# A change to a kernel

A Trainium2 kernel in raw Bass. Each change is traced through the code before it is run; then its result is given, and at the end why.

## The inputs

From the reference program:

~~~python
D_MODEL = 1024
BATCH = 1
SEQ = 256
DEPTH = 2
N_EVEN = (DEPTH + 1) // 2
N_ODD = DEPTH // 2
EPS = 1e-6
GRID_W = 64
MEM_LEN = 256
MEM_HEADS = 4
MEM_HEAD_DIM = 64
MEM_WIDTH = MEM_HEADS * MEM_HEAD_DIM
NA_HEADS = 12
NA_HEAD_DIM = 64
NA_WIDTH = NA_HEADS * NA_HEAD_DIM
NA_WIN_ROWS = 8
NA_WIN_COLS = 16
NA_QBLOCK = 16
NA_BAND = 32
GLA_HEADS = 4
GLA_DK = 96
GLA_DV = 192
GLA_KW = GLA_HEADS * GLA_DK
GLA_VW = GLA_HEADS * GLA_DV
GLA_GATE_RANK = 16
GLA_GATE_NORM = 16.0
GLA_CHUNK = 64
D_FF = 2816
N_EXPERTS = 8
TOP_K = 2
D_FF_EXPERT = 3584
MOE_BLOCK = 256
MIX_WIDTH = NA_WIDTH + MEM_WIDTH
EVEN_IN = 3 * NA_WIDTH + MEM_WIDTH
ODD_IN = 2 * GLA_KW + 2 * GLA_VW + 2 * GLA_GATE_RANK + MEM_WIDTH
kernel_name = "hybrid_natten_gla_moe_encoder"
_drawn_inputs = setup_inputs
def setup_inputs(seed: int = 0) -> dict:
    key = jax.random.key(seed)
    ks = iter(jax.random.split(key, 32))
    D = D_MODEL
    def nrm(shape, scale):
        return scale * jax.random.normal(next(ks), shape, jnp.float32)
    def gain(shape):
        return 1.0 + nrm(shape, 0.02)
    return {
        "x": nrm((BATCH, SEQ, D), 1.0),
        "mem": nrm((BATCH, MEM_LEN, D), 1.0),
        "even_norm1": gain((N_EVEN, D)),
        "even_w_in": nrm((N_EVEN, D, EVEN_IN), D ** -0.5),
        "even_rpb": nrm((N_EVEN, NA_HEADS, 2 * NA_WIN_ROWS - 1, 2 * NA_WIN_COLS - 1), 0.2),
        "even_w_out": nrm((N_EVEN, MIX_WIDTH, D), MIX_WIDTH ** -0.5),
        "even_norm2": gain((N_EVEN, D)),
        "even_w_gate": nrm((N_EVEN, D, D_FF), D ** -0.5),
        "even_w_up": nrm((N_EVEN, D, D_FF), D ** -0.5),
        "even_w_down": nrm((N_EVEN, D_FF, D), D_FF ** -0.5),
        "odd_norm1": gain((N_ODD, D)),
        "odd_w_in": nrm((N_ODD, D, ODD_IN), D ** -0.5),
        "odd_w_gk_fwd": nrm((N_ODD, GLA_GATE_RANK, GLA_KW), GLA_GATE_RANK ** -0.5),
        "odd_b_gk_fwd": nrm((N_ODD, GLA_KW), 0.1),
        "odd_w_gk_bwd": nrm((N_ODD, GLA_GATE_RANK, GLA_KW), GLA_GATE_RANK ** -0.5),
        "odd_b_gk_bwd": nrm((N_ODD, GLA_KW), 0.1),
        "odd_g_norm": gain((N_ODD, GLA_DV)),
        "odd_w_out": nrm((N_ODD, MIX_WIDTH, D), MIX_WIDTH ** -0.5),
        "odd_norm2": gain((N_ODD, D)),
        "odd_w_router": nrm((N_ODD, D, N_EXPERTS), D ** -0.5),
        "odd_w_gate": nrm((N_ODD, N_EXPERTS, D, D_FF_EXPERT), D ** -0.5),
        "odd_w_up": nrm((N_ODD, N_EXPERTS, D, D_FF_EXPERT), D ** -0.5),
        "odd_w_down": nrm((N_ODD, N_EXPERTS, D_FF_EXPERT, D), D_FF_EXPERT ** -0.5),
        "mem_norm": gain((D,)),
        "w_mem_kv": nrm((D, 2 * MEM_WIDTH), D ** -0.5),
        "final_norm": gain((D,)),
    }
def setup_inputs(seed=0):
    import zlib
    import numpy as np
    out = dict(_drawn_inputs(seed))
    spreads = {}
    factors = {'even_norm1': 2.964,
     'odd_b_gk_fwd': 17.678,
     'mem_norm': 8.0,
     'final_norm': 21.973,
     'even_norm2': 5.982,
     'odd_w_gk_fwd': 7.024,
     'odd_w_gk_bwd': 8.0,
     'odd_b_gk_bwd': 8.0,
     'odd_g_norm': 59.508,
     'odd_norm2': 8.0,
     'odd_norm1': 2.762}
    for name, (base, spread) in spreads.items():
        noise = np.random.default_rng([zlib.crc32(name.encode()), seed]).standard_normal(out[name].shape)
        drawn = base * np.exp(spread * noise) if base else spread * noise
        out[name] = __import__('jax').numpy.asarray(drawn.astype(out[name].dtype))
    for name, factor in factors.items():
        out[name] = (out[name] * factor).astype(out[name].dtype)
    return out
~~~

## The kernel

This version passes the check below. Parts that the changes do not touch are left out, as marked.

~~~python
from contextlib import ExitStack
import concourse.bass as bass
from concourse import mybir
ALU = mybir.AluOpType
ACT = mybir.ActivationFunctionType
F32 = mybir.dt.float32
F32R = mybir.dt.float32r
I32 = mybir.dt.int32
U32 = mybir.dt.uint32
AX_X = mybir.AxisListType.X
P = 128
D = 1024
T = 256
TT = T // P
KD = D // P
# ... lines 16 to 25 left out
KW, VW = GH * DK, GH * DV
# ... lines 27 to 34 left out
CUT = 3
# ... lines 36 to 38 left out
FC = 512
# ... lines 40 to 62 left out
BY_TOKEN = [(t, n) for t in range(TT) for n in range(2)]
# ... lines 64 to 74 left out
    (a, i, _), (b, k, _) = found
# ... lines 76 to 124 left out
def build(nc, col, tables, shifts, x, mem, gains, rpb, gate_aug, g_norm, router, mem_kv, even_in, even_out,
          even_gate, even_up, even_down, odd_in, odd_out, exp_gate, exp_up, exp_down, out):
    with ExitStack() as ctx:
        def sb(name, shape, dt=F32):
            return ctx.enter_context(nc.sbuf_tensor(name, shape, dt))
        def sem(name):
            return ctx.enter_context(nc.semaphore(name))
        ps = ctx.enter_context(nc.psum_tensor("ps", [P, 8, 512], F32))
# ... lines 133 to 136 left out
        xn = sb("xn", [P, TT, D])
        xt_both = sb("xt_both", [P, KD, 2 * T], F32R)
        xt_hi, xt_lo = xt_both[:, :, 0:T], xt_both[:, :, T:2 * T]
        hT_hi = sb("hT_hi", [P, 2, 512], F32R)
        hT_lo = sb("hT_lo", [P, 2, 512], F32R)
        gain = sb("gain", [P, D])
# ... lines 143 to 147 left out
        rstd = sb("rstd", [P, 6 * TT])
        gain_of = sb("gain_of", [P, 5 * KD])
# ... lines 150 to 220 left out
        xn_flat = xn[:].rearrange("p t d -> p (t d)")
# ... lines 222 to 227 left out
        pick = take(TT * P).rearrange("p (t s) -> p t s", t=TT)
# ... lines 229 to 234 left out
        gx_hi, gx_lo = xt_hi[:, :, 0:P], xt_lo[:, :, 0:P]
        y_rows = arena[:, r_at + D:r_at + 2 * D]
        row_pick = xt_both[:, 0:TT, P:2 * P]
        y_hi, y_lo = xt_both[:, 2:4, :], xt_both[:, 4:6, :]
# ... lines 239 to 245 left out
                at += HALF * halves
            return pieces
        def cum_ps(d):
            return ps[0:DK, 6 - 2 * d:8 - 2 * d, :].rearrange("p b (n c) -> p (b n) c", c=CH)
        def mixed(pair, p):
            return pair[0][:, p, :] if p < 4 else pair[1][:, (p - 4) // 2, T * (p % 2):T * (p % 2 + 1)]
        def turn_ps(i, b):
            return ps[:, b + 2 if i == 2 else b, :]
        def out0_ps(c, t):
            return ps[:, (0, 1, 6, 7)[2 * c + t], :]
        def o_ps(i, t):
            return ps[:, 6 + i % 2, DV * t:DV * (t + 1)]
        def turned_ps(bank, tokens):
            return ps[:, bank, :].rearrange("p (k t) -> p k t", k=2)[:, :, tokens]
        def out_ps(first_bank, c, t):
            return ps[:, 4 + (first_bank + 2 * c + t) % 4, :]
        top[0] = r_at
        def by_expert():
            return take(TT * E).rearrange("p (t e) -> p t e", t=TT)
        h_turned = arena[:, 0:KD * T].rearrange("p (k t) -> p k t", k=KD)
        r_logit, r_cand, r_rest, r_mask, r_past, r_place = (by_expert() for _ in range(6))
# ... lines 267 to 270 left out
        r_m1, r_m2, r_idx, r_gap, r_gap_exp, r_w1 = (take(TT) for _ in range(6))
# ... lines 272 to 279 left out
        landed = [sem(f"landed_{r}") for r in range(RAW)]
        moe_land = [sem(f"moe_land_{q}") for q in range(MOE_SEMS)]
        hi_ready, lo_ready, slot_done = sem("hi_ready"), sem("lo_ready"), sem("slot_done")
        tables_in, rpb_in, mem_in, x_in, gain_in, gains_in, early_in = (
            sem("tables_in"), sem("rpb_in"), sem("mem_in"), sem("x_in"), sem("gain_in"), sem("gains_in"), sem("early_in"))
        gnorm_in, router_in, gate_w_in, stored = (
            sem("gnorm_in"), sem("router_in"), sem("gate_w_in"), sem("stored"))
        half_ready, zT_ones, at_zeroed = sem("half_ready"), sem("zT_ones"), sem("at_zeroed")
        sumsq_ready, eps_added, rstd_ready, gains_turned, gains_ready = (
            sem("sumsq_ready"), sem("eps_added"), sem("rstd_ready"), sem("gains_turned"), sem("gains_ready"))
        xn_ready = [sem(f"xn_ready_{t}") for t in range(TT)]
        turned, xt_hi_ready, xt_lo_ready = sem("turned"), sem("xt_hi_ready"), sem("xt_lo_ready")
        kv_copied_a, kv_copied_v = sem("kv_copied_a"), sem("kv_copied_v")
        rp_zeroed, rp_parts, bias_mm, bias_ready = sem("rp_zeroed"), sem("rp_parts"), sem("bias_mm"), sem("bias_ready")
        in0_copied_a, in0_copied_v = sem("in0_copied_a"), sem("in0_copied_v")
        scores_done, scores_max, probs_exp, probs_ready, probs_turned, probsT_ready, heads_done = (
            sem("scores_done"), sem("scores_max"), sem("probs_exp"), sem("probs_ready"),
            sem("probs_turned"), sem("probsT_ready"), sem("heads_done"))
        root_spread, root_kept, ff_scaled = sem("root_spread"), sem("root_kept"), sem("ff_scaled")
        mix_hi, mix_lo, out_bank, out_added = sem("mix_hi"), sem("mix_lo"), sem("out_bank"), sem("out_added")
        ff_rest, ff_sum, ff_silu, ff_hid, ff_hi, ff_lo, ff_bank, ff_added = (
            sem("ff_rest"), sem("ff_sum"), sem("ff_silu"), sem("ff_hid"), sem("ff_hi"), sem("ff_lo"), sem("ff_bank"), sem("ff_added"))
        in1_copied_a, in1_copied_v = sem("in1_copied_a"), sem("in1_copied_v")
        root1_spread, root1_kept, rstd2_ready, qm1_ready = (
            sem("root1_spread"), sem("root1_kept"), sem("rstd2_ready"), sem("qm1_ready"))
        gk_zeroed, zT_ready, gate_done, gate_abs, gate_exp, gate_ln, gate_ready = (
            sem("gk_zeroed"), sem("zT_ready"), sem("gate_done"), sem("gate_abs"), sem("gate_exp"),
            sem("gate_ln"), sem("gate_ready"))
        cum_done, blast_ready, decay_ready, exps_done, diff_ready, qk_ready = (
            sem("cum_done"), sem("blast_ready"), sem("decay_ready"),
# ... lines 310 to 315 stand in the diff
        sgn_ready, o_turned = sem("sgn_ready"), sem("o_turned")
        rt_ready, h_turns, h_copied_a, h_copied_v = (
            sem("rt_ready"), sem("h_turns"), sem("h_copied_a"), sem("h_copied_v"))
        dve_own = sem("dve_own")
        logits_done, gap_ready, gap_exp, masks_ready, ranks_done, units_ready = (
            sem("logits_done"), sem("gap_ready"), sem("gap_exp"), sem("masks_ready"),
            sem("ranks_done"), sem("units_ready"))
        silu_ready, hid_ready, hid_turned, hT_hi_ready, hT_lo_ready = (
            sem("silu_ready"), sem("hid_ready"), sem("hid_turned"), sem("hT_hi_ready"), sem("hT_lo_ready"))
        pick_ready, gathered, gx_hi_ready, gx_lo_ready = (
            sem("pick_ready"), sem("gathered"), sem("gx_hi_ready"), sem("gx_lo_ready"))
        slots_cleared, row_ids_in, slots_ready, slots_kept, slots_in = (
            sem("slots_cleared"), sem("row_ids_in"), sem("slots_ready"), sem("slots_kept"), sem("slots_in"))
        y_half, y_ready, slot_known, h_kept, pool_turn2 = (
            sem("y_half"), sem("y_ready"), sem("slot_known"), sem("h_kept"), sem("pool_turn2"))
        pool_turn, rows_kept, rows_known, rows_in = (
            sem("pool_turn"), sem("rows_kept"), sem("rows_known"), sem("rows_in"))
        y_hi_ready, y_lo_ready, y_spread, h_summed = (
            sem("y_hi_ready"), sem("y_lo_ready"), sem("y_spread"), sem("h_summed"))
        h_back = [sem(f"h_back_{t}") for t in range(TT)]
# ... lines 336 to 338 left out
        def _(sp):
            def put(n, src):
                if n >= RAW:
                    sp.wait_ge(lo_ready, n - RAW + 1)
                k, width = src.shape[1], src.shape[2]
                sp.dma_start(raw[:, n % RAW, 0:k * width].rearrange("p (k n) -> p k n", k=k),
                             src).then_inc(landed[n % RAW], 16)
# ... lines 346 to 348 left out
            def next_gain(i):
                sp.dma_start(gain[:], gains[i:i + 1, :].partition_broadcast(P)).then_inc(gain_in, 16)
            sp.dma_start(mem_sb, mem.rearrange("(t p) d -> p t d", p=P)).then_inc(mem_in, 16)
            sp.dma_start(cst[:, 0:EARLY], tables[:, 0:EARLY]).then_inc(early_in, 16)
            sp.dma_start(gain_rows, gains[0:5, :].rearrange("g (k p) -> (g k) p", p=P)).then_inc(gains_in, 16)
            put(0, mem_kv.rearrange(kp, p=P)[:, 0:4, :])
            sp.dma_start(h[:], x.rearrange("(t p) d -> p t d", p=P)).then_inc(x_in, 16)
            put(1, mem_kv.rearrange(kp, p=P)[:, 4:8, :])
            sp.dma_start(shift, shifts).then_inc(rpb_in, 16)
            sp.wait_ge(rp_zeroed, 1)
            for q in range(0, P, 32):
                sp.dma_start(rp_a[q:q + RPB_C], rpb).then_inc(rpb_in, 16)
            halves(S_IN0, even_in, 512 * IN0_BLOCKS[0], 512)
            sp.dma_start(cst[:, EARLY:], tables[:, EARLY:]).then_inc(tables_in, 16)
            sp.dma_start(rt_sb[:], router.rearrange(kp, p=P)).then_inc(router_in, 16)
            at_unused, at_ids = col["unused"][0], col["row_ids"][0]
            sp.dma_start(slots_by_unit, tables[:, at_unused:at_unused + 2 * UCOLS].rearrange("p (u w) -> p u w", w=2)
                         ).then_inc(slots_cleared, 16)
            sp.dma_start(slot_pair[:].rearrange("p j t w -> p (j t w)"), tables[:, at_ids:at_ids + 4 * TT]
                         ).then_inc(row_ids_in, 16)
            sp.dma_start(gnb, g_norm.partition_broadcast(P)).then_inc(gnorm_in, 16)
# ... lines 370 to 374 left out
            for c in range(FF_N + 1):
# ... lines 376 to 379 left out
                    put(ff_slot("down", c - 1), d3[:, 2 * (c - 1):2 * c, :])
                if c == 3:
                    sp.wait_ge(gk_zeroed, 1)
                    for d in range(2):
                        cols = slice(KW * d, KW * (d + 1))
                        sp.dma_start(gk_w[RANK * d:RANK * (d + 1), cols], gate_aug[0:RANK, cols]).then_inc(gate_w_in, 16)
                    sp.dma_start(gk_w[2 * RANK:2 * RANK + 1, :], gate_aug[RANK:RANK + 1, :]).then_inc(gate_w_in, 16)
            for i, (c0, width) in enumerate(IN1_COLS):
# ... lines 388 to 395 stand in the diff
                src = {}
                for c in range(NC):
                    for half in range(2):
                        cols = slice(FC * c, FC * (c + 1))
                        src[moe_slot("gate", c, half)] = wg[:, 4 * half:4 * half + 4, cols]
                        src[moe_slot("up", c, half)] = wu[:, 4 * half:4 * half + 4, cols]
                        src[moe_slot("down", c, half)] = wd[:, 4 * c + 2 * half:4 * c + 2 * half + 2, :]
                for j in range(count):
                    if first_unit and j < MOE_AHEAD + 1:
                        if j == RAW:
                            sp.wait_ge(o_turned, 3)
                        if j < RAW or j == MOE_AHEAD:
                            sp.wait_ge(lo_ready, S_MOE + (j - RAW if j < RAW else j - MOE_AHEAD) + 1)
                    else:
                        sp.wait_ge(lo_ready, base + (S_MOE + j - MOE_AHEAD + 1))
                    pieces = moe_raw(j)
                    k = src[j].shape[1] // len(pieces)
                    for i, (_, dst) in enumerate(pieces):
                        sp.dma_start(dst.rearrange("p (k n) -> p k n", k=k),
                                     src[j][:, k * i:k * (i + 1), :]).then_inc(moe_land[j % MOE_SEMS], 16)
            expert_loads(0, 0, first_unit=True)
            with sp.Fori(1, E) as u:
                expert_loads(u * UNIT_SLOTS, u)
            sp.wait_ge(units_ready, 1)
            n_more = sp.value_load(unit_i[0:1, 0:1], min_val=0, max_val=3)
            for i in range(MAX_UNITS - E):
                with sp.If(n_more > i):
                    e = sp.value_load(unit_i[0:1, 1 + i:2 + i], min_val=0, max_val=E - 1)
                    expert_loads((E + i) * UNIT_SLOTS, e)
            for t in range(TT):
                sp.wait_ge(xn_ready[t], 6)
            next_gain(5)
            sp.wait_ge(h_kept, (n_more + (E - 1)) * 16 + 16 * (TT + 1))
            for t in range(TT):
                sp.dma_start(h[:, t, :], h_rows[P * t:P * (t + 1), :]).then_inc(h_back[t], 16)
            for n in range(2):
                for t in range(TT):
                    cols = slice(512 * n, 512 * (n + 1))
                    sp.wait_ge(xn_ready[t], (8 if t == 0 else 6) + n + 1)
                    sp.dma_start(out[P * t:P * (t + 1), cols], xn[:, t, cols]).then_inc(stored, 16)
            sp.wait_ge(stored, 16 * 2 * TT)
        @block.scalar
        def _(act):
            cut = [0]
            def high_to(last):
                while cut[0] <= last:
# ... lines 442 to 449 left out
                    act.activation(w_hi[:, n % CUT, 0:w], raw[:, n % RAW, 0:w], ACT.Copy).then_inc(hi_ready, 1)
# ... lines 451 to 454 left out
            def mean_squares(i, src, pieces):
                for t, n in pieces:
                    cols = slice(512 * n, 512 * (n + 1))
                    act.activation(xn[:, t, cols], src[:, t, cols], ACT.Square, scale=float(D) ** -0.5,
                                   accum_out=ss[:, TT * i + t, n:n + 1]).then_inc(sumsq_ready, 1)
            def turned_high(i):
                for b in range(4):
                    act.wait_ge(turned, 4 * i + b + 1)
                    for k in (2 * b, 2 * b + 1):
                        ins = act.activation((memT_hi if i == 0 else xt_hi)[:, k, :],
                                             turn_ps(i, b)[:, T * (k % 2):T * (k % 2 + 1)], ACT.Copy,
                                             scale=gain_of[:, KD * i + k:KD * i + k + 1])
                    ins.then_inc(xt_hi_ready, 1)
            def norm(i, src, tokens):
                for t in tokens:
                    k = TT * i + t
                    act.wait_ge(rstd_ready, k + 1)
                    for n in range(2):
                        cols = slice(512 * n, 512 * (n + 1))
                        act.activation(xn[:, t, cols], src[:, t, cols], ACT.Copy,
                                       scale=rstd[:, k:k + 1]).then_inc(xn_ready[t], 1)
            def exps(m):
                for a in range(2):
# ... lines 478 to 481 left out
                    for t in range(TT):
                        src = ps[:, 2 + a, T * t:T * (t + 1)] if PAIRS0[m] >= 6 else s_a[:, a, t, :]
                        act.activation(s_a[:, a, t, :], src, ACT.Exp, bias=stat[:, n, t, 0:1],
                                       accum_out=stat[:, n, t, 1:2]).then_inc(probs_exp, 1)
            def probs_high(m, a):
# ... lines 487 to 490 left out
                act.activation(pT_a[:, a].rearrange("p j q -> p (j q)"), ps[:, 4, :], ACT.Copy).then_inc(probsT_ready, 1)
            def mixed_high(m):
                act.wait_ge(heads_done, 2 * m + 2)
                act.activation(mixed((xt_hi, hT_hi), PAIRS0[m]), ps[:, 5, 0:T], ACT.Copy).then_inc(mix_hi, 1)
# ... lines 495 to 506 left out
            for b in range(2):
                act.activation(mkT[:, b, :], ps[:, 4 + b, 0:T], ACT.Copy).then_inc(kv_copied_a, 1)
            def in0_copy(b):
                act.wait_ge(slot_done, S_IN0 + 2 * b + 2)
                c = IN0_BLOCKS[b]
                src = ps[:, 0, :]
                if c < 3:
                    dst, src = qkT[:, 4 * c:4 * c + 2, :], src.rearrange("p (i t) -> p i t", i=2)
                elif c == 3:
                    dst = v0[:, 0, 0:512]
                else:
                    dst, src = v0[:, :, 512:768], src.rearrange("p (t n) -> p t n", t=TT)
                act.activation(dst, src, ACT.Copy, scale=float(HEAD) ** -0.5 if c < 2 else 1.0).then_inc(in0_copied_a, 1)
# ... lines 520 to 551 left out
            def second_part(dst, bank):
                act.activation(dst.rearrange("p (j t) -> p j t", j=2), ps[:, bank:bank + 2, T:2 * T],
                               ACT.Copy).then_inc(ff_rest, 1)
            for c in range(FF_N):
# ... lines 556 to 561 left out
                if c == 0:
                    act.wait_ge(root_spread, 1)
                    act.activation(root_row, ps[:, 4, 0:T], ACT.Copy).then_inc(root_kept, 1)
# ... lines 565 to 573 left out
                act.activation(hT_hi[:, c % 2, :], hid[:, c % 2, :], ACT.Copy).then_inc(ff_hi, 1)
# ... lines 575 to 586 left out
            act.activation(root1_row, ps[:, 6, 0:T], ACT.Copy).then_inc(root1_kept, 1)
            products(I_Q + 1)
            act.activation(qg[0:DK, 0:2, :], pair_of(qg, 0), ACT.Copy, scale=float(DK) ** -0.5).then_inc(in1_copied_a, 1)
# ... lines 590 to 592 left out
            for i in range(4):
                g = glog[:, i // 2, i % 2, :]
                act.wait_ge(gate_abs, i + 1)
                act.activation(g, g, ACT.Exp, scale=-1.0).then_inc(gate_exp, 1)
# ... lines 597 to 601 left out
            act.activation(kg[0:DK, 0:2, :], pair_of(kg, 2), ACT.Copy).then_inc(in1_copied_a, 1)
# ... lines 603 to 605 left out
            for d in range(2):
                for dst, sign in ((qe, 1.0), (ke, -1.0)):
                    act.activation(dst[0:DK, d].rearrange("p (n c) -> p n c", c=CH), cum_ps(d), ACT.Exp,
                                   scale=sign).then_inc(exps_done, 1)
                act.activation(decay[0:DK, d], blast[0:DK, d], ACT.Exp).then_inc(decay_ready, 1)
            def gates_silu(c):
                products(I_G + 2 * c + 1)
                for t in range(TT):
                    ins = act.activation(sg[:, t, 384 * c:384 * (c + 1)], ps[:, 2 * c + t, 0:384], ACT.Silu,
                                         scale=rstd[:, 3 * TT + t:3 * TT + t + 1])
                ins.then_inc(in1_copied_a, 1)
            gates_silu(0)
            for d in range(2):
                act.wait_ge(kd_turned, 2 * d + 2)
                act.activation(kdt[:, d], ps[:, 4 + 2 * d:6 + 2 * d, 0:KW], ACT.Copy).then_inc(kdt_ready, 1)
# ... lines 621 to 629 left out
            def mem1_probs(p):
                for i in (16 + 2 * p, 17 + 2 * p):
# ... lines 632 to 634 left out
                    act.activation(pT_b[:, i % 2].rearrange("p j q -> p (j q)"), ps[:, 6 + i % 2, :],
                                   ACT.Copy).then_inc(probsT_ready, 1)
            def mem1_high(p):
                act.wait_ge(heads_done, 18 + 2 * p)
                act.activation(hT_hi[:, 0, T * p:T * (p + 1)], ps[:, 3, 0:T], ACT.Copy).then_inc(mix_hi, 1)
# ... lines 640 to 647 left out
            act.activation(v1[:, 0, 0:384], ps[:, 0, 0:384], ACT.Copy, scale=rstd2[:, 0:1]).then_inc(in1_copied_a, 1)
# ... lines 649 to 653 left out
            act.activation(v1[:, 0, 384:768], ps[:, 2, 0:384], ACT.Copy, scale=rstd2[:, 0:1]).then_inc(in1_copied_a, 1)
            mem1_high(1)
            high_to(I_V + 3 + CUT)
            def heads_high(b):
                act.wait_ge(o_turned, b + 1)
                act.activation(xt_hi[:, 2 * b:2 * b + 2, :],
                               ps[:, b, :].rearrange("p (k t) -> p k t", k=2), ACT.Copy).then_inc(mix_hi, 1)
            for i in range(GH):
# ... lines 662 to 664 left out
                for t in range(TT):
# ... lines 666 to 668 left out
                    act.activation(junk[:, k % 2, :], o_ps(i, t), ACT.Square, scale=rstd[:, 3 * TT + t:3 * TT + t + 1],
# ... lines 670 to 672 left out
            def h_copy(turns, dst, src):
                act.wait_ge(h_turns, turns)
                act.activation(dst, src, ACT.Copy).then_inc(h_copied_a, 1)
# ... lines 676 to 679 left out
            h_copy(1, h_turned[:, 0:2, :], turned_ps(0, slice(0, T)))
            high_to(S_OUT1 + 2 + CUT)
            act.wait_ge(out_added, 4 + 3)
            mean_squares(4, h, [(0, 1)])
            for t in range(TT):
                cols = slice(P * t, P * (t + 1))
                h_copy(2 + t, h_turned[:, 4:6, cols], turned_ps(2, cols))
# ... lines 687 to 705 stand in the diff
                    j, n = done[0], S_MOE + done[0]
                    so_far, per_unit = moe_landed(j)
                    act.wait_ge(moe_land[j % MOE_SEMS],
                                u * per_unit + (so_far + (per_unit if j >= UNIT_SLOTS else 0)))
                    act.wait_ge(slot_done, u * UNIT_SLOTS + (n - CUT + 1))
                    for at, src in moe_raw(j):
                        ins = act.activation(w_hi[:, n % CUT, at:at + src.shape[1]], src, ACT.Copy)
# ... lines 713 to 718 left out
            def rest_of_unit(u, last):
                done = [moe_slot("gate", 0, 1) + CUT + 1]
                end = UNIT_SLOTS - 1 if last else UNIT_SLOTS - 1 + CUT
                def hT_high(i):
# ... lines 723 to 725 left out
                    act.activation(hT_hi[:, i % 2, :], ps[:, 4, :], ACT.Copy).then_inc(hT_hi_ready, 1)
# ... lines 727 to 742 left out
                for n in range(2):
# ... lines 744 to 748 left out
                    if last:
                        act.activation(y_hi[:, n, :], ps[:, 5 + n, :], ACT.Copy,
                                       scale=slot_wt[:, 0:1]).then_inc(y_hi_ready, 1)
                    else:
                        act.activation(y_rows[:, 512 * n:512 * (n + 1)], ps[:, 5 + n, :], ACT.Copy,
                                       scale=slot_wt[:, 0:1]).then_inc(y_ready, 1)
# ... lines 755 to 765 left out
            act.wait_ge(xn_ready[0], 8)
            act.wait_ge(rstd_ready, 5 * TT + 1)
            for n in range(2):
                cols = slice(512 * n, 512 * (n + 1))
                act.activation(xn[:, 0, cols], xn[:, 0, cols], ACT.Copy,
                               scale=rstd[:, 5 * TT:5 * TT + 1]).then_inc(xn_ready[0], 1)
        @block.gpsimd
        def _(pool):
# ... lines 774 to 776 left out
            def inverse_root(i):
                for t in range(TT):
                    k = TT * i + t
                    pool.wait_ge(eps_added, k + 1)
                    pool.tensor_tensor(rstd[:, k:k + 1], ss[:, k, 0:1], mhalf[:, 0:1], ALU.pow
                                       ).then_inc(rstd_ready, 1)
# ... lines 783 to 786 left out
            pool.wait_ge(rstd_ready, 6)
# ... lines 788 to 794 left out
            for i in range(GH):
                pool.wait_ge(o_squared, TT * (i + 1))
                k = slice(TT * i, TT * (i + 1))
                pool.tensor_scalar(gss[:, 1, k], gss[:, 0, k], 1.0 / DV, EPS, ALU.mult, ALU.add).then_inc(o_ms, 1)
# ... lines 799 to 804 left out
            for b in range(TT + 1):
                pool.wait_ge(xn_ready[b % TT], 6)
                nc.gpsimd.dma_start(xn_rows[P * b:P * (b + 1), :], xn[:, b % TT, :]).then_inc(rows_kept, 16)
# ... lines 808 to 834 left out
        def _(dve):
# ... lines 836 to 842 left out
            def low_to(last):
                while cut[0] <= last:
# ... lines 845 to 847 left out
                    dve.tensor_tensor(w_lo[:, n % CUT, 0:w], raw[:, n % RAW, 0:w],
                                      w_hi[:, n % CUT, 0:w].bitcast(F32), ALU.subtract).then_inc(lo_ready, 1)
# ... lines 850 to 856 left out
                    dve.wait_ge(sumsq_ready, 4 * i + pieces.index((t, 1)) + 1)
                    dve.tensor_scalar(ss[:, k, 0:1], ss[:, k, 0:1], ss[:, k, 1:2], EPS, ALU.add,
                                      ALU.add).then_inc(eps_added, 1)
            def norm(i, src, tokens):
                for t in tokens:
                    k = TT * i + t
                    dve.wait_ge(rstd_ready, k + 1)
                    for n in range(2):
# ... lines 865 to 878 stand in the diff
                    hi, lo = (memT_hi, memT_lo) if i == 0 else (xt_hi, xt_lo)
                    for k in (2 * b, 2 * b + 1):
                        ins = dve.scalar_tensor_tensor(lo[:, k, :], turn_ps(i, b)[:, T * (k % 2):T * (k % 2 + 1)],
                                                       gain_of[:, KD * i + k:KD * i + k + 1], hi[:, k, :].bitcast(F32),
                                                       ALU.mult, ALU.subtract)
                    ins.then_inc(xt_lo_ready, 1)
            def scores_shifted(m):
                for a in range(2):
# ... lines 887 to 900 left out
            def probs_scaled(m):
                for a in range(2):
# ... lines 903 to 906 left out
                    for t in range(TT):
                        dve.tensor_scalar(s_a[:, a, t, :], s_a[:, a, t, :], stat[:, n, t, 2:3], None,
                                          ALU.mult).then_inc(probs_ready, 1)
            def mixed_low(m):
                dve.wait_ge(mix_hi, m + 1)
                p = PAIRS0[m]
                dve.tensor_tensor(mixed((xt_lo, hT_lo), p), ps[:, 5, 0:T], mixed((xt_hi, hT_hi), p).bitcast(F32),
                                  ALU.subtract).then_inc(mix_lo, 1)
# ... lines 915 to 921 left out
            def h_copy(turns, dst, src):
                dve.wait_ge(h_turns, turns)
                dve.tensor_copy(dst, src).then_inc(h_copied_v, 1)
# ... lines 925 to 934 left out
            dve.tensor_copy(gain_of[:], ps[:, 7, 0:5 * KD]).then_inc(gains_ready, 1)
# ... lines 936 to 950 left out
            for q in (64, 96):
                r0 = DR0 - q // 32 % 2
                dve.wait_ge(rp_parts, q // 32 + 1)
                dve.tensor_tensor(rp_cut[q:q + 32], rp_a[q:q + 32, :, r0:r0 + NDR], rp_cut[q:q + 32].bitcast(F32),
                                  ALU.subtract).then_inc(rp_parts, 1)
# ... lines 956 to 958 left out
            def in0_copy(b):
                dve.wait_ge(slot_done, S_IN0 + 2 * b + 2)
                c = IN0_BLOCKS[b]
                src = ps[:, 1, :].rearrange("p (i t) -> p i t", i=2)
# ... lines 963 to 968 left out
                else:
                    dve.tensor_copy(qkT[:, 4 * c + 2:4 * c + 4, :], src).then_inc(in0_copied_v, 1)
# ... lines 971 to 994 left out
            dve.tensor_tensor(rt_gained[:], rt_sb[:], gain_of[:, 4 * KD:5 * KD].unsqueeze(2).broadcast_to([P, KD, E]),
                              ALU.mult).then_inc(rt_ready, 1)
# ... lines 997 to 1094 left out
            def mem1_norm(p):
                for i in (16 + 2 * p, 17 + 2 * p):
# ... lines 1097 to 1099 left out
                    for t in range(TT):
                        dve.tensor_scalar(s_b[:, i % 3, t, :], s_b[:, i % 3, t, :], stat[:, i, t, 2:3], None,
                                          ALU.mult).then_inc(probs_ready, 1)
            def mem1_low(p):
                dve.wait_ge(mix_hi, 9 + p)
                dve.tensor_tensor(hT_lo[:, 0, T * p:T * (p + 1)], ps[:, 3, 0:T],
                                  hT_hi[:, 0, T * p:T * (p + 1)].bitcast(F32), ALU.subtract).then_inc(mix_lo, 1)
# ... lines 1107 to 1117 left out
            ins.then_inc(sgn_ready, 1)
# ... lines 1119 to 1123 left out
            dve.tensor_scalar(v1[:, 1, 0:384], ps[:, 1, 0:384], rstd2[:, 1:2], None, ALU.mult).then_inc(in1_copied_v, 1)
# ... lines 1125 to 1128 left out
            dve.tensor_scalar(v1[:, 1, 384:768], ps[:, 0, 0:384], rstd2[:, 1:2], None, ALU.mult).then_inc(in1_copied_v, 1)
            mem1_low(1)
            def o_norm(i):
                c = slice(DV * i, DV * (i + 1))
                dve.wait_ge(o_rstd, i + 1)
                for t in range(TT):
                    dve.scalar_tensor_tensor(o1[:, t, c], o_ps(i, t), gss[:, 2, TT * i + t:TT * i + t + 1],
                                             sg[:, t, c], ALU.mult, ALU.mult).then_inc(o_ready, 1)
# ... lines 1137 to 1140 left out
            for i in range(GH):
# ... lines 1142 to 1170 left out
                if i >= 1:
                    dve.wait_ge(sgn_ready, 1)
                    o_norm(i - 1)
            for b in range(3):
# ... lines 1175 to 1177 left out
                dve.tensor_tensor(xt_lo[:, 2 * b:2 * b + 2, :], ps[:, b, :].rearrange("p (k t) -> p k t", k=2),
                                  xt_hi[:, 2 * b:2 * b + 2, :].bitcast(F32), ALU.subtract).then_inc(mix_lo, 1)
# ... lines 1180 to 1196 left out
            def first_of_largest(src, m, cand, idx, onehot):
                mark(dve.tensor_reduce(m, src, AX_X, ALU.max))
                settle()
                mark(dve.tensor_tensor(cand, src, over_e(m), ALU.is_equal))
                settle()
                mark(dve.scalar_tensor_tensor(cand, cand, -100.0, over_t(i8), ALU.mult, ALU.add))
# ... lines 1203 to 1211 left out
            mark(dve.scalar_tensor_tensor(r_rest, r_one1, NEG, r_logit, ALU.mult, ALU.add))
# ... lines 1213 to 1215 left out
            mark(dve.tensor_tensor(r_gap, r_m2, r_m1, ALU.subtract))
            settle()
            dve.wait_ge(rstd_ready, 5 * TT)
            dve.tensor_tensor(r_gap, r_gap, rstd[:, 4 * TT:5 * TT], ALU.mult).then_inc(gap_ready, 1)
# ... lines 1220 to 1225 left out
            dve.tensor_tensor(slot_pair[:, 1, :, 1], r_gap_exp, slot_pair[:, 0, :, 1], ALU.mult).then_inc(slots_ready, 1)
            dve.wait_ge(ranks_done, 1)
            dve.wait_ge(masks_ready, 1)
            mark(dve.scalar_tensor_tensor(r_cand, ps[:, 1, 0:TT * E].rearrange("p (t e) -> p t e", t=TT), 1.0,
                                          r_mask, ALU.add, ALU.mult))
            settle()
            mark(dve.tensor_scalar(u_slot, r_cand, -1.0, None, ALU.add))
            settle()
            for t in range(TT):
                k = 4 * TT + t
                dve.tensor_scalar(pick[:, t, :], iota, u_slot[:, t, 0:1], rstd[:, k:k + 1], ALU.is_equal, ALU.mult
# ... lines 1237 to 1246 stand in the diff
            mark(dve.tensor_tensor_scan(r_number, const("ones")[:, 0:E], r_over, 0.0, ALU.mult, ALU.add))
            settle()
            for j in range(3):
                mark(dve.scalar_tensor_tensor(r_sel[:, j, :], r_number, float(j + 1), r_over,
                                              ALU.is_equal, ALU.mult))
            settle()
            mark(dve.tensor_tensor(r_prod, r_sel, i8.unsqueeze(1).broadcast_to([P, 3, E]), ALU.mult))
            mark(dve.tensor_copy(unit_f[:, 0:1], r_number[:, E - 1:E]))
            settle()
# ... lines 1256 to 1269 stand in the diff
                    dve.wait_ge(hi_ready, u * UNIT_SLOTS + (n + 1))
                    for at, src in moe_raw(done[0]):
                        cols = slice(at, at + src.shape[1])
                        ins = dve.tensor_tensor(w_lo[:, n % CUT, cols], src,
                                                w_hi[:, n % CUT, cols].bitcast(F32), ALU.subtract)
                    ins.then_inc(lo_ready, 1)
                    done[0] += 1
            def hidden_product(u, j0, c):
                dve.wait_ge(slot_done, u * UNIT_SLOTS + (S_MOE + j0 + moe_slot("up", c, 1) + 1))
# ... lines 1279 to 1287 stand in the diff
            settle()
            mark(dve.tensor_scalar(r_shift, r_shift, float(E - 2), float(P), ALU.add, ALU.mult))
            settle()
            mark(dve.tensor_tensor(r_past, r_past, over_t(r_shift), ALU.mult))
            settle()
            mark(dve.tensor_tensor(r_place, r_place, r_past, ALU.add))
            settle()
            mark(dve.tensor_tensor(r_prods, r_one, r_place.unsqueeze(1).broadcast_to([P, 2, TT, E]), ALU.mult))
# ... lines 1296 to 1301 left out
            low_unit(0, begun, up_end)
# ... lines 1303 to 1305 left out
            def rest_of_unit(u, last):
                done = [up_end + 1]
                end = UNIT_SLOTS - 1 if last else UNIT_SLOTS - 1 + CUT
                def hT_low(i):
                    dve.wait_ge(hT_hi_ready, u * NC + (i + 1))
                    dve.tensor_tensor(hT_lo[:, i % 2, :], ps[:, 4, :], hT_hi[:, i % 2, :].bitcast(F32),
                                      ALU.subtract).then_inc(hT_lo_ready, 1)
                for c in range(1, NC):
                    low_unit(u, done, min(moe_slot("gate", c, 1) + CUT, end))
                    hT_low(c - 1)
                    if c < NC - 1:
                        low_unit(u, done, moe_slot("up", c, 1) + CUT)
# ... lines 1318 to 1337 left out
                low_unit(u, done, UNIT_SLOTS - 2)
                hT_low(NC - 1)
                if last:
                    low_unit(u, done, end)
                else:
                    gather_low(u + 1, 0)
                    low_unit(u, done, UNIT_SLOTS - 1)
                    gather_low(u + 1, 1)
                    low_unit(u, done, end)
                    low_unit(u, done, UNIT_SLOTS + up_end)
# ... lines 1348 to 1350 left out
            rest_of_unit(n_more + (E - 1), True)
            for n in range(2):
                dve.wait_ge(y_hi_ready, n + 1)
                dve.scalar_tensor_tensor(y_lo[:, n, :], ps[:, 5 + n, :], slot_wt[:, 0:1], y_hi[:, n, :].bitcast(F32),
                                         ALU.mult, ALU.subtract).then_inc(y_lo_ready, 1)
            for t in range(TT):
                dve.wait_ge(h_back[t], 16)
            for q, (t, n) in enumerate(BY_HALF):
# ... lines 1359 to 1365 stand in the diff
                dve.tensor_tensor(xn[:, 0, cols], h[:, 0, cols], gain[:, cols], ALU.mult).then_inc(xn_ready[0], 1)
            dve.wait_ge(rstd_ready, 5 * TT + 2)
            for n in range(2):
                cols = slice(512 * n, 512 * (n + 1))
                dve.scalar_tensor_tensor(xn[:, 1, cols], h[:, 1, cols], rstd[:, 5 * TT + 1:5 * TT + 2], gain[:, cols],
                                         ALU.mult, ALU.mult).then_inc(xn_ready[1], 1)
        @block.tensor
        def _(pe):
# ... lines 1374 to 1382 left out
            xt = (xt_hi, xt_lo)
            hT = (hT_hi, hT_lo)
            def turn(i):
                norms = i if i < 2 else i - 1
                for t in range(TT):
                    for k in range(KD):
                        if k % 4 == 0:
                            pe.wait_ge(xn_ready[t], 2 * norms + k // 4 + 1)
                        o = T * (k % 2) + P * t
                        ins = pe.transpose(ps[:, k // 2, o:o + P], xn[:, t, P * k:P * (k + 1)], ident)
# ... lines 1393 to 1398 left out
            def project(n0, groups, fresh=None, bank_done=None, halves=range(2), before_last=None, second=(),
                        left=tokens_of, last_in=0):
                for half in halves:
# ... lines 1402 to 1406 left out
                    for g, (dst, form, tok, cols) in enumerate(groups):
# ... lines 1408 to 1477 left out
            pe.transpose(ps[:, 7, 0:5 * KD], gain_rows, ident[0:5 * KD, 0:5 * KD]).then_inc(gains_turned, 1)
# ... lines 1479 to 1811 left out
            def router_products(t, ks, copied):
                pe.wait_ge(h_copied_a, copied)
                pe.wait_ge(h_copied_v, copied)
                for k in ks:
                    ins = pe.matmul(ps[:, t, 0:E], h_turned[:, k, tok[t]], rt_gained[:, k, :],
                                    start=(k == 0), stop=(k == KD - 1))
# ... lines 1818 to 1820 left out
                for t in range(TT):
                    router_products(t, range(0, 4), 1)
                turn_h(0, range(4, 8), 4 + 3).then_inc(h_turns, 1)
            project_out(0, range(2), fresh=[(mix_lo, 12), (mix_lo, 13)], before_last=lambda: turn_heads(2))
            project_out(1, range(1))
            turn_h(0, range(0, 4), 4 + 1)
            turn_h(1, range(0, 4), 4 + 2).then_inc(h_turns, 1)
            project_out(1, range(1, 2), before_last=first_of_router, last_in=1)
# ... lines 1829 to 1848 stand in the diff
            pe.wait_ge(units_ready, 1)
            n_more = pe.value_load(unit_i[0:1, 0:1], min_val=0, max_val=3)
            gx = (gx_hi, gx_lo)
            def unit(u, last):
                def cut_slot(j, k):
                    pe.wait_ge(lo_ready, u * UNIT_SLOTS + (S_MOE + j + 1))
                    return [a[:, (S_MOE + j) % CUT, :].rearrange("p (k n) -> p k n", k=k) for a in (w_hi, w_lo)]
                def hidden(kind, c):
                    for half in range(2):
                        if kind == "gate" and c == 0:
                            pe.wait_ge(gx_lo_ready, u * 2 + (half + 1))
                        w = cut_slot(moe_slot(kind, c, half), 4)
                        for k4 in range(4):
                            k = 4 * half + k4
                            ins = mul3(ps[:, 2 * (c % 2) + (kind == "up"), :], part(gx, k), part(w, k4),
                                       k == 0, k == KD - 1)
# ... lines 1865 to 1887 left out
                def turn_rows(u, b):
# ... lines 1889 to 1892 left out
                    ins.then_inc(gathered, 1)
# ... lines 1894 to 1960 left out
~~~

## The check

Each version is built for the chip and then run in the instruction-level simulator with its race detector on. The run must end, and the outputs must be finite and agree with the reference within bounds. A version can fail by a data race, a semaphore race, a deadlock, NaN or inf, wrong values, a read of memory that it has not written, or a refusal by the build. The simulator fills memory that was never written with NaN and refuses most reads of bytes that still belong to an earlier tile.

## Change 1, to the kernel above

~~~diff
--- before.py
+++ after.py
@@ -310,6 +310,7 @@
             sem("exps_done"), sem("diff_ready"), sem("qk_ready"))
         kd_exp, kd_ready, kd_turned, kdt_ready = (
             sem("kd_exp"), sem("kd_ready"), sem("kd_turned"), sem("kdt_ready"))
+        first_gathered, first_hi = sem("first_gathered"), sem("first_hi")
         state_done, states_ready, at_done, at_ready, o_done, o_squared, o_ms, o_rstd, o_ready = (
             sem("state_done"), sem("states_ready"), sem("at_done"), sem("at_ready"), sem("o_done"),
             sem("o_squared"), sem("o_ms"), sem("o_rstd"), sem("o_ready"))
@@ -388,8 +389,6 @@
                 halves(S_IN1 + 2 * i, odd_in, c0, width)
             for c in range(2):
                 halves(S_OUT1 + 2 * c, odd_out, 512 * c, 512)
-            sp.wait_ge(sgn_ready, 1)
-            next_gain(4)
             def expert_loads(base, e, count=UNIT_SLOTS, first_unit=False):
                 wg, wu, wd = (w[bass.ds(e, 1)].rearrange("e (k p) f -> p (e k) f", p=P)
                               for w in (exp_gate, exp_up, exp_down))
@@ -687,19 +686,26 @@
             act.wait_ge(out_added, 4 + 4)
             mean_squares(4, h, [(1, 1)])
             high_to(S_MOE - 1 + CUT)
+            norm(4, h, range(1))
             act.wait_ge(gap_ready, 1)
             act.activation(r_gap_exp, r_gap, ACT.Exp).then_inc(gap_exp, 1)
+            norm(4, h, range(1, TT))
             def gather_high(v, b):
                 act.wait_ge(gathered, v * 2 + (b + 1))
-                act.activation(gx_hi[:, 4 * b:4 * b + 4, :],
-                               ps[:, 2 + b, :].rearrange("p (k t) -> p k t", k=4),
-                               ACT.Copy).then_inc(gx_hi_ready, 1)
-            for b in range(2):
-                act.wait_ge(gathered, b + 1)
                 for k in range(4 * b, 4 * b + 4):
                     ins = act.activation(gx_hi[:, k, :], ps[:, 2 + b, P * (k % 4):P * (k % 4 + 1)], ACT.Copy,
                                          scale=gain_of[:, 4 * KD + k:4 * KD + k + 1])
                 ins.then_inc(gx_hi_ready, 1)
+            def gained_high(k):
+                return act.activation(gx_hi[:, k, :], ps[:, 2 + k // 4, P * (k % 4):P * (k % 4 + 1)], ACT.Copy,
+                                      scale=gain_of[:, 4 * KD + k:4 * KD + k + 1])
+            for b in range(2):
+                act.wait_ge(first_gathered, b + 1)
+                gained_high(4 * b)
+                gained_high(4 * b + 1).then_inc(first_hi, 1)
+                act.wait_ge(gathered, b + 1)
+                gained_high(4 * b + 2)
+                gained_high(4 * b + 3).then_inc(gx_hi_ready, 1)
             act.wait_ge(units_ready, 1)
             def high_unit(u, done, last):
                 while done[0] <= last:
@@ -865,14 +871,6 @@
                         cols = slice(512 * n, 512 * (n + 1))
                         dve.tensor_scalar(xn[:, t, cols], src[:, t, cols], rstd[:, k:k + 1], None, ALU.mult
                                           ).then_inc(xn_ready[t], 1)
-            def norm_gained(i, src):
-                dve.wait_ge(gain_in, 16 * (i - 3))
-                for t, n in BY_TOKEN:
-                    cols = slice(512 * n, 512 * (n + 1))
-                    k = TT * i + t
-                    dve.wait_ge(rstd_ready, k + 1)
-                    dve.scalar_tensor_tensor(xn[:, t, cols], src[:, t, cols], rstd[:, k:k + 1], gain[:, cols],
-                                             ALU.mult, ALU.mult).then_inc(xn_ready[t], 1)
             def turned_low(i):
                 for b in range(4):
                     dve.wait_ge(xt_hi_ready, 4 * i + b + 1)
@@ -1237,10 +1235,11 @@
                                   ).then_inc(pick_ready, 1)
             def gather_low(v, b):
                 dve.wait_ge(gx_hi_ready, v * 2 + (b + 1))
-                dve.tensor_tensor(gx_lo[:, 4 * b:4 * b + 4, :],
-                                  ps[:, 2 + b, :].rearrange("p (k t) -> p k t", k=4),
-                                  gx_hi[:, 4 * b:4 * b + 4, :].bitcast(F32), ALU.subtract
-                                  ).then_inc(gx_lo_ready, 1)
+                for k in range(4 * b, 4 * b + 4):
+                    ins = dve.scalar_tensor_tensor(gx_lo[:, k, :], ps[:, 2 + b, P * (k % 4):P * (k % 4 + 1)],
+                                                   gain_of[:, 4 * KD + k:4 * KD + k + 1], gx_hi[:, k, :].bitcast(F32),
+                                                   ALU.mult, ALU.subtract)
+                ins.then_inc(gx_lo_ready, 1)
             dve.wait_ge(ranks_done, 2)
             mark(dve.tensor_scalar(r_over, ps[:, 0, 0:E], float(P), None, ALU.is_gt))
             settle()
@@ -1256,14 +1255,18 @@
             mark(dve.tensor_reduce(unit_f[:, 1:4], r_prod, AX_X, ALU.add))
             settle()
             dve.tensor_copy(unit_i[:], unit_f).then_inc(units_ready, 1)
+            def gained_low(k):
+                return dve.scalar_tensor_tensor(gx_lo[:, k, :], ps[:, 2 + k // 4, P * (k % 4):P * (k % 4 + 1)],
+                                                gain_of[:, 4 * KD + k:4 * KD + k + 1], gx_hi[:, k, :].bitcast(F32),
+                                                ALU.mult, ALU.subtract)
+            for b in range(2):
+                dve.wait_ge(first_hi, b + 1)
+                gained_low(4 * b)
+                gained_low(4 * b + 1)
+                dve.wait_ge(gx_hi_ready, b + 1)
+                gained_low(4 * b + 2)
+                gained_low(4 * b + 3).then_inc(gx_lo_ready, 1)
             low_to(S_MOE - 1 + CUT)
-            for b in range(2):
-                dve.wait_ge(gx_hi_ready, b + 1)
-                for k in range(4 * b, 4 * b + 4):
-                    ins = dve.scalar_tensor_tensor(gx_lo[:, k, :], ps[:, 2 + b, P * (k % 4):P * (k % 4 + 1)],
-                                                   gain_of[:, 4 * KD + k:4 * KD + k + 1], gx_hi[:, k, :].bitcast(F32),
-                                                   ALU.mult, ALU.subtract)
-                ins.then_inc(gx_lo_ready, 1)
             def low_unit(u, done, last):
                 while done[0] <= last:
                     n = S_MOE + done[0]
@@ -1279,9 +1282,8 @@
                 dve.wait_ge(silu_ready, u * NC + ((NC if j0 else 0) + c + 1))
                 dve.tensor_tensor(hid[:, c % 2, :], silu_sb[:, c % 2, :], ps[:, 2 * (c % 2) + 1, :],
                                   ALU.mult).then_inc(hid_ready, 1)
-            norm_gained(4, h)
             begun = [CUT]
-            low_unit(0, begun, 1 + CUT)
+            low_unit(0, begun, 3 + CUT)
             mark(dve.tensor_tensor(r_shift, r_number, i8, ALU.subtract))
             mark(dve.tensor_scalar(r_past, u_slot, float(P) - 0.5, None, ALU.is_gt))
             mark(dve.scalar_tensor_tensor(r_place, over_t(i8), float(P), u_slot, ALU.mult, ALU.add))
@@ -1359,7 +1361,7 @@
                 dve.wait_ge(y_spread, q + 1)
                 hs = h[:, t, 512 * n:512 * (n + 1)]
                 dve.tensor_tensor(hs, hs, ps[:, q, :], ALU.add).then_inc(h_summed, 1)
-            dve.wait_ge(gain_in, 16 * 2)
+            dve.wait_ge(gain_in, 16)
             for t in range(TT):
                 cols = slice(512 * t, 512 * (t + 1))
                 add_eps(5, BY_HALF, range(t, t + 1))
@@ -1829,20 +1831,25 @@
             router_products(0, range(4, 8), 2)
             turn_h(1, range(4, 8), 4 + 4).then_inc(h_turns, 1)
             router_products(1, range(4, 8), 3).then_inc(logits_done, 1)
-            for _ in range(9):
-                pe.matmul(ps[:, 4, :], xt_hi[:, 0, 0:P], xt_both[:, 0, :], start=True, stop=True)
+            def unread_products(count):
+                for _ in range(count):
+                    pe.matmul(ps[:, 4, :], xt_hi[:, 0, 0:P], xt_both[:, 0, :], start=True, stop=True)
+            unread_products(12)
             pe.wait_ge(masks_ready, 1)
             before, ones = const("before"), const("ones")
             pe.matmul(ps[:, 1, 0:E], before, r_mask[:, 0, :], start=True, stop=True)
             for dst, second in ((ps[:, 1, E:2 * E], before), (ps[:, 0, 0:E], ones)):
                 pe.matmul(dst, ones, r_mask[:, 0, :], start=True, stop=False)
                 pe.matmul(dst, second, r_mask[:, 1, :], start=False, stop=True).then_inc(ranks_done, 1)
+            unread_products(4)
             def gather(b):
                 pe.wait_ge(pick_ready, 2)
                 for k in range(4 * b, 4 * b + 4):
                     for t in range(TT):
                         ins = pe.matmul(ps[:, 2 + b, P * (k % 4):P * (k % 4 + 1)], h[:, t, P * k:P * (k + 1)],
                                         pick[:, t, :], start=(t == 0), stop=(t == 1))
+                    if k % 4 == 1:
+                        ins.then_inc(first_gathered, 1)
                 ins.then_inc(gathered, 1)
             for b in range(2):
                 gather(b)
~~~

### Trace

1. Hunks in order.
- Semaphores: adds `first_gathered`, `first_hi`.
- SP: drops `sp.wait_ge(sgn_ready, 1)` and `next_gain(4)`; `gain`, `gain_in`.
- ACT: adds `norm(4, h, range(1))` and `norm(4, h, range(1, TT))`; writes `xn`, reads `h`, `rstd[:, 8:10]`, increments `xn_ready`. `gather_high` now scales per k by `gain_of[:, 32+k]`. The first gather copy splits in halves on `first_gathered` and `gathered`; PSUM banks 2, 3; `gx_hi`.
- DVE: removes `norm_gained`; `gather_low` becomes per-k with the gain; the first low part splits on `first_hi` and `gx_hi_ready` and moves before `low_to`; `low_unit(0, begun, 3 + CUT)`; final `gain_in` wait 32 → 16.
- PE: 12 and 4 unread matmuls into bank 4; `first_gathered` incremented at `k % 4 == 1` in `gather`.

2. `gain_in` count. `next_gain` is now called once, `next_gain(5)`, so `gain_in` reaches 16 and `dve.wait_ge(gain_in, 16)` is met only by that DMA. No printed reader of `gain` precedes it once `norm_gained` is gone. The removed `sgn_ready` wait guarded only `next_gain(4)`; the expert loads keep their own `lo_ready` and `o_turned` waits, and `o_turned >= 3` follows `o_norm`, which follows `dve.wait_ge(sgn_ready, 1)`. `next_gain(5)` still sits behind `xn_ready[t] >= 6`. The counts agree.

3. `xn_ready` count. `turn(i)` waits `2 * norms + k // 4 + 1`, and the pool waits `xn_ready[b % TT] >= 6`: two per tile from each of three norms, the third formerly `norm_gained(4, h)`. ACT's `norm(4, ...)` gives two increments per tile as well, so 4 → 6. Later DVE brings tile 0 to 8, ACT to 10, matching `(8 if t == 0 else 6) + n + 1`. Totals are unchanged.

4. ACT `norm(4)` against `mean_squares(4)`. Both write `xn[:, t, cols]` on ACT. For t = 0, k = 8: `act.wait_ge(rstd_ready, 9)`. The pool increments it after `eps_added >= 9`, which DVE gives after `sumsq_ready >= 16 + pieces.index((t, 1)) + 1`. That covers the Square of (0, 1); `sumsq_ready` is a count from one engine, so the earlier pieces are counted too. For t = 1, k = 9 waits 10, after the Square of (1, 1), issued just above. Could the wait close a cycle? `rstd_ready >= 9` needs only `sumsq_ready`, DVE's `add_eps(4)` and `inverse_root(4)`; DVE itself waits `rstd_ready >= 5 * TT` before `gap_ready`, so `add_eps(4)` precedes anything DVE needs from ACT's `gap_exp`. No cycle appears.

5. Values. `xn_rows` now holds `h * rstd` without the gain, and `gather_high`/`gather_low` for later units multiply by `gain_of[:, 4 * KD + k]` after the transpose, where the partition is the feature `128k + p`. `gain_of` is `[P, 40]`; indices 32..39 are in range and were written by `dve.tensor_copy(gain_of[:], ps[:, 7, 0:5 * KD])`. The product is the same as before. Other readers of `xn_rows` lie in left-out lines and are not judged.

6. Unread matmuls. Bank 4 gets 3 more before the ranks and 4 after `ranks_done`. They read `xt_both[:, 0, :]`, which includes `gx_hi[:, 0, :]` and `gx_lo[:, 0, :]`. ACT writes `gx_hi[:, 0, :]` after `first_gathered >= 1`, incremented on a later matmul; the Trainium skill, "PSUM — Partial Sum Buffer", states that matmuls start and complete in program order, so those reads are finished. DVE reads banks 0 and 1 at that time (`ps[:, 0, 0:E]`, `ps[:, 1, ...]`), not bank 4. The last readers of bank 4 are left out; the new four come later on PE than the original nine.

7. The split gather, run by hand. b = 0: matmuls for k = 0, 1, 2, 3 write `ps[:, 2, 0:128]`, `128:256`, `256:384`, `384:512`, all 128 partitions, all in bank 2. After k = 1, t = 1: `first_gathered` = 1. PE has no wait between k = 1 and k = 2 (`pe.wait_ge(pick_ready, 2)` is above the loop), so it goes straight on with four more matmuls into bank 2, columns 256..511. After k = 3: `gathered` = 1. b = 1: k = 5 gives `first_gathered` = 2, then k = 6, 7 write bank 3 columns 256..511.

8. ACT on the same bank. `act.wait_ge(first_gathered, 1)` is followed by `gained_high(0)` and `gained_high(1)`, reading `ps[:, 2, 0:128]` and `ps[:, 2, 128:256]`. Is anything ordering these reads with PE's writes for k = 2, 3? ACT's `act.wait_ge(gathered, b + 1)` comes only after the two reads; PE waits on neither `first_hi` nor any ACT semaphore inside `gather`. The byte ranges are disjoint, but the Trainium skill, "PSUM — Partial Sum Buffer", states that two different engines on one bank and quadrant collide even at disjoint columns, and that the guard must be by bank and quadrant, not by address. Both accesses span all four quadrants of bank 2. The finding: a TensorE write and a ScalarE read of bank 2 that nothing orders, repeated for bank 3 at b = 1.

9. DVE on the same bank. `dve.wait_ge(first_hi, 1)` then `gained_low(0)`, `gained_low(1)` read `ps[:, 2, 0:256]`. `first_hi` = 1 says only that ACT finished k = 0, 1. ACT then reads `ps[:, 2, 256:512]` in `gained_high(2)` and `gained_high(3)` with no wait on DVE, and PE's k = 2, 3 writes are not covered by `first_hi` either. The same skill page counts a ScalarE read with a VectorE read as a collision. In the old code DVE waited `gx_hi_ready >= b + 1`, after all of ACT's reads of the bank; the new first half lacks that. This is a second unordered pair, met after the one in step 8.

10. Moved low part and `low_unit`. The gained lows now precede `low_to(S_MOE - 1 + CUT)`. ACT's `high_to(S_MOE - 1 + CUT)` stands before ACT's gather copies and needs `slot_done` for slots up to `S_MOE - 1` and landed data; its remaining waits are left out, as is how far DVE's earlier `low_to` went. `gap_exp` already came after that `high_to` and DVE's routing depended on it before the change, so no new dependence is added. `low_unit(0, begun, 6)` needs `hi_ready` for j up to 6, hence `slot_done` for j up to 3, which PE gives with `lo_ready` j ≤ 3 and `gx_lo_ready`, both issued earlier on DVE; ACT's order there is left out. No cycle shows in the printed lines.

11. Build. Two semaphores are added; the total cannot be formed from the printed lines but the visible ones are near 140, against the 256 on the core, of which some are reserved. Each `then_inc` lands on a distinct matmul (k = 1 and k = 3). `scalar_tensor_tensor` takes one PSUM tensor input and SBUF operands starting at partition 0.

12. Weighing. Counts and values hold in steps 2 to 5, and no deadlock is visible. The accesses of step 8 lack an ordering edge on every schedule, so a detector that tracks PSUM by bank should flag ACT's read of bank 2 against PE's writes for k = 2, 3; step 9 gives a second such pair. The forecast is a data race in the form of a PSUM bank conflict, the remaining doubt being whether disjoint columns are flagged.

Verdict before the run: it fails with a data race (chance of passing: 7 in 100).

### Result

The version failed with a data race.

~~~text
PsumBankConflict: PSUM bank conflict (core 0): Activation READ(ps) and the earlier PE WRITE(ps) both use PSUM bank 2, partitions 0-31, and nothing orders them: the earlier instruction is PE instruction #2682 and engine Activation is only synchronized with PE instructions through #2678.
Prior Instruction I-7183 :  PE Matmult out=[dt.float32@ps_set+1408:[[4096, 128], [1, 128]]] in=[dt.float32@arena_set+2176:[[13464, 128], [1, 128]], dt.float32@h_set+1408:[[2048, 128], [1, 128]]] start_tensor_calc=False stop_tensor_calc=True tile_size=(128, 128) tile_position=(0, 0)  update:S[gathered]++1
Current Instruction I-2021 : ACT Activation wait:S[first_gathered]>=1 out=[dt.float32r@xt_both_set:[[4096, 128], [1, 128]]] in=[dt.float32@ps_set+1024:[[4096, 128], [1, 128]], 0, dt.float32@gain_of_set+32:[[40, 128], [1, 1]], 0] func=ActivationFunctionType.Copy 
~~~

## Trying a fix

Step 8 found it: ACT's read at ps_set+1024 is k = 0, the PE write at 1408 is k = 3, and #2678 and #2682 close k = 1 and k = 3. Step 9's second pair shares the cause. Each pair of k needs its own bank: 2, 3, 4, 1.

~~~diff
--- before.py
+++ after.py
@@ -260,4 +260,6 @@
         def out_ps(first_bank, c, t):
             return ps[:, 4 + (first_bank + 2 * c + t) % 4, :]
+        def first_gather_ps(k):
+            return ps[:, (2, 3, 4, 1)[k // 2], P * (k % 2):P * (k % 2 + 1)]
         top[0] = r_at
         def by_expert():
@@ -698,5 +700,5 @@
                 ins.then_inc(gx_hi_ready, 1)
             def gained_high(k):
-                return act.activation(gx_hi[:, k, :], ps[:, 2 + k // 4, P * (k % 4):P * (k % 4 + 1)], ACT.Copy,
+                return act.activation(gx_hi[:, k, :], first_gather_ps(k), ACT.Copy,
                                       scale=gain_of[:, 4 * KD + k:4 * KD + k + 1])
             for b in range(2):
@@ -1257,5 +1259,5 @@
             dve.tensor_copy(unit_i[:], unit_f).then_inc(units_ready, 1)
             def gained_low(k):
-                return dve.scalar_tensor_tensor(gx_lo[:, k, :], ps[:, 2 + k // 4, P * (k % 4):P * (k % 4 + 1)],
+                return dve.scalar_tensor_tensor(gx_lo[:, k, :], first_gather_ps(k),
                                                 gain_of[:, 4 * KD + k:4 * KD + k + 1], gx_hi[:, k, :].bitcast(F32),
                                                 ALU.mult, ALU.subtract)
@@ -1847,5 +1849,5 @@
                 for k in range(4 * b, 4 * b + 4):
                     for t in range(TT):
-                        ins = pe.matmul(ps[:, 2 + b, P * (k % 4):P * (k % 4 + 1)], h[:, t, P * k:P * (k + 1)],
+                        ins = pe.matmul(first_gather_ps(k), h[:, t, P * k:P * (k + 1)],
                                         pick[:, t, :], start=(t == 0), stop=(t == 1))
                     if k % 4 == 1:
~~~

Each first_gathered or gathered now releases a bank that the gather writes no more, and DVE follows ACT one bank behind. DVE's rank reads of bank 1 precede pick_ready; bank 4 held unread products. The up product reuses bank 1 only after gx_lo_ready reaches 2. No semaphore count changes. The risks are a left-out user of bank 1 or 4 and a hidden fault in the moved norms or low parts; a pass is likelier. Chance of passing: 85 in 100.

The patched version passed the check.

The run confirms that one bank per pair of k cures the fault (the patched version was not run on a chip). The patch adds no wait and keeps the early start; its price is that the first gather also occupies banks 4 and 1, which nothing else may use meanwhile without an order. "Each pair of k needs its own bank" is too strong: waits could also order one bank, at the cost of overlap. The forecast names left-out users of banks 1 and 4 as its risk; the check found no conflict there.

## Why change 1 failed

The rule comes from the Trainium skill, "PSUM — Partial Sum Buffer": two engines on one bank and quadrant collide even at disjoint columns. Before the change ACT waited for `gathered` and DVE for `gx_hi_ready`, each raised after the other engine's last access to the bank. On a chip an overlap in time raises a collision error and colliding readers mostly get wrong data, so the harm is real.

The trace in hindsight. Steps 7 and 8 decided it and hold. The result settles the doubt of step 12: disjoint columns of one bank are flagged. The message reports one pair and not that of step 9; the printed waits do not order that pair either, and the patched version no longer has it. Steps 5, 6 and 10 rested partly on left-out lines, and step 11 on a count of semaphores that the printed lines do not complete; the patched version keeps what the change did there, apart from the banks, and passed, so the check found no cycle, wrong value or build refusal in it.

To carry over. When a change adds an earlier semaphore increment inside a loop of matmuls so that a reader can start sooner, check which PSUM bank the remaining matmuls and the other reading engine touch; every access that another engine makes to that bank and quadrant must be ordered before the read or after it, not only the accesses to the columns read.
